# A change to a kernel

A Trainium2 kernel in raw Bass. Each change is traced through the code before it is run; then its result is given, and at the end why.

## The inputs

From the reference program:

~~~python
D_MODEL = 1024
BATCH = 1
SEQ = 512
DEPTH = 1
PLE_DIM = 256
EPS = 1e-6
GLA_HEADS = 4
GLA_DK = D_MODEL // 2 // GLA_HEADS
GLA_DV = D_MODEL // GLA_HEADS
GLA_RANK = 16
GLA_TAU = 16.0
GLA_CHUNK = 64
GLA_QK_W = GLA_HEADS * GLA_DK
GLA_V_W = GLA_HEADS * GLA_DV
ATT_GROUPS = ((128, 1), (512, 4), (2048, 16))
ATT_HEADS_PER_GROUP = 4
ATT_HEAD_DIM = 128
N_ATT_GROUPS = len(ATT_GROUPS)
N_ATT_HEADS = N_ATT_GROUPS * ATT_HEADS_PER_GROUP
ATT_W = ATT_HEADS_PER_GROUP * ATT_HEAD_DIM
ATT_BLOCK = 128
REL_BUCKETS = 32
REL_MAX_DIST = 2048
D_FF = 4 * D_MODEL
NEG_INF = -1e30
SPLIT_SIZES = (GLA_QK_W, GLA_QK_W, GLA_V_W, GLA_V_W, GLA_RANK,
               N_ATT_GROUPS * 3 * ATT_W, 2 * D_MODEL)
IN_COLS = sum(SPLIT_SIZES)
DEPTH_2 = 2
CHUNK = 64
A_HEADS = 4
A_WIDTH = D_MODEL
A_HEAD_DIM = A_WIDTH // A_HEADS
CONV_WIDTH = 4
B_HEADS = 8
B_WIDTH = D_MODEL
B_HEAD_DIM = B_WIDTH // B_HEADS
SB_BLOCK = 128
POOL_WINDOWS = (2, 4, 8, 16)
C_GROUPS = len(POOL_WINDOWS)
def setup_inputs(seed=0):
    out = dict(first_inputs(seed))
    for name, value in second_inputs(seed + 1).items():
        if name != "x":
            out[name + "_2"] = value
    return out
def setup_inputs(seed=0):
    import zlib
    import numpy as np
    out = dict(_drawn_inputs(seed))
    spreads = {}
    factors = {'ln1': 2.82,
     'b_a': 2.754,
     'gla_gn': 5.937,
     'ln3': 200.0,
     'post_norm_g_2': 2.889,
     'bias_i_2': 64.0,
     'head_norm_g_2': 4.201,
     'ln2': 7.067,
     'p': 3.075,
     'w_pp': 3.098,
     'w_pg': 4.45}
    for name, (base, spread) in spreads.items():
        noise = np.random.default_rng([zlib.crc32(name.encode()), seed]).standard_normal(out[name].shape)
        drawn = base * np.exp(spread * noise) if base else spread * noise
        out[name] = __import__('jax').numpy.asarray(drawn.astype(out[name].dtype))
    for name, factor in factors.items():
        out[name] = (out[name] * factor).astype(out[name].dtype)
    return out
~~~

## The kernel

This version passes the check below. Parts that the changes do not touch are left out, as marked.

~~~python
from contextlib import ExitStack
import numpy as np
import concourse.bass as bass
from concourse import mybir
F32 = mybir.dt.float32
F32R = mybir.dt.float32r
U32 = mybir.dt.uint32
ACT = mybir.ActivationFunctionType
ALU = mybir.AluOpType
AX = mybir.AxisListType.X
P = 128
SEQ = 512
MT = SEQ // P
D = 1024
KD = D // P
NCOL = 512
RING = 8
EPS = 1e-6
NEG = -1e30
GLA_HEADS, GLA_DK, GLA_DV, GLA_RANK, GLA_TAU, CHUNK = 4, 128, 256, 16, 16.0, 64
# ... lines 21 to 23 left out
REL_BUCKETS, REL_MAX_DIST = 32, 2048
D_FF, PLE = 4 * D, 256
LSTM_HEADS, LSTM_HD, CONV = 4, 256, 4
LO_AT = 32
# ... lines 28 to 35 left out
def bucket_one_hot():
    out = np.zeros((REL_BUCKETS + 1, sum(DIAG)), np.float32)
    half = REL_BUCKETS // 2
    for g, (window, dil) in enumerate(ATT_GROUPS):
        for e in range(DIAG[g]):
            steps = (2 * P - 1 - e) if g == 0 else (P - 1 - e)
            ok = 0 <= steps <= P if g < 2 else steps >= 0 and steps % 4 == 0
            row = REL_BUCKETS
            if ok:
# ... lines 45 to 47 left out
                row = dist if dist < half else min(far, REL_BUCKETS - 1)
# ... lines 49 to 62 left out
    def slab(name, w, col, row=0, rows=D, banks=MT):
        slabs.append(Slab(name, [w[row + k * P:row + (k + 1) * P, col:col + NCOL] for k in range(rows // P)], banks))
# ... lines 65 to 110 left out
    for at, name in enumerate(("lstm_k", "lstm_v")):
# ... lines 112 to 114 left out
    for at, name in enumerate(("lstm_o", "lstm_z")):
# ... lines 116 to 118 left out
        for at, name in enumerate(("sb_q", "sb_k", "sb_v")):
# ... lines 120 to 141 left out
    first = bank0 = used0 = 0
    filled = [0] * 4
    for at, s in enumerate(slabs):
        s.at, s.first, s.bank0, s.used0, s.end = at, first, bank0, used0, bank0 + s.banks
# ... lines 146 to 154 left out
def two_blocks(nc, W, out):
    slabs = plan_slabs(W)
    by_name = {}
# ... lines 158 to 162 left out
    with ctx:
        def sb(name, shape, dt=F32):
            return ctx.enter_context(nc.sbuf_tensor(name, shape, dt))
        def sem(name):
            return ctx.enter_context(nc.semaphore(name))
        w_raw = sb("w_raw", [P, RING, NCOL])
        w_hi = sb("w_hi", [P, RING, NCOL], F32R)
        w_lo = sb("w_lo", [P, RING, NCOL], F32R)
        act_hi = sb("act_hi", [P, KD, SEQ], F32R)
        act_lo = sb("act_lo", [P, KD, SEQ], F32R)
# ... lines 173 to 180 left out
        ident = sb("ident", [P, P])
# ... lines 182 to 186 left out
        sel = sb("sel", [LO_AT + LSTM_HEADS, LSTM_HEADS, P], F32R)
# ... lines 188 to 203 left out
        lstm_dec = sb("lstm_dec", [LSTM_HEADS, MT])
# ... lines 205 to 207 left out
        work = ctx.enter_context(nc.psum_tensor("work", [P, 4, 512], F32))
# ... lines 209 to 221 left out
        even_r_row, ones, even_diag = early[:, 0:SEQ], early[:, SEQ:SEQ + P], early[:, 2 * SEQ:3 * SEQ]
# ... lines 223 to 231 left out
        normed_x = {"ln1": view(4096, MT, D), "ln2": view(0, MT, D), "pre0": view(8192, MT, D), "pre1": view(18432, MT, D)}
# ... lines 233 to 235 left out
        gla_b, k_tok = view(10240, 4, SEQ), view(10240, 4, SEQ)
        gla_v = view(12288, MT, D)
        gla_state = view(16384, 2, GLA_HEADS, GLA_DV)
# ... lines 239 to 245 stand in the diff
        att_p = [view(4096, 4, 4 * KEYS[0]), view(8192, 4, 4 * KEYS[1]), view(10240, 4, 4 * KEYS[2])]
        att_q, att_k = view(12288, 4, SEQ), view(14336, 4, SEQ)
        att_v = [view(12288, MT, SEQ), view(14336, MT, SEQ), view(16384, MT, SEQ)]
# ... lines 249 to 260 left out
        row = {k: view(16400 + i * SEQ, SEQ)[0:LSTM_HEADS, :] for i, k in enumerate(
# ... lines 262 to 266 left out
        if_rows = view(16400 + 8 * SEQ, SEQ)[0:2 * LSTM_HEADS, :]
# ... lines 268 to 282 left out
        raw_loaded = [sem(f"raw_loaded{j}") for j in range(RING)]
        hi_ready, lo_ready = sem("hi_ready"), sem("lo_ready")
        block_used = sem("block_used")
        proj_full, proj_free = sem("proj_full"), sem("proj_free")
        act_hi_ready, act_ready = sem("act_hi_ready"), sem("act_ready")
        aux_hi_ready, aux_ready = sem("aux_hi_ready"), sem("aux_ready")
        turned = sem("turned")
        vec_step, act_step, pool_step = sem("vec_step"), sem("act_step"), sem("pool_step")
# ... lines 291 to 298 left out
        ones_ready, gla_a_copied = sem("ones_ready"), sem("gla_a_copied")
# ... lines 300 to 312 left out
        p_scaled, pt_full, pv_done, att_o_copied = sem("p_scaled"), sem("pt_full"), sem("pv_done"), sem("att_o_copied")
        pt_copied = [sem(f"pt_copied{g}") for g in range(3)]
        mix_ready = sem("mix_ready")
        squared = sem("squared")
# ... lines 317 to 322 stand in the diff
        inter_hi, parts_ready = sem("inter_hi"), sem("parts_ready")
        lstm_cols_full, lstm_cols_ready = sem("lstm_cols_full"), sem("lstm_cols_ready")
        conv_tap, conv_done, conv_silu = sem("conv_tap"), sem("conv_done"), sem("conv_silu")
        qk_full, neg_e_full, inter_full, lstm_kt_full = sem("qk_full"), sem("neg_e_full"), sem("inter_full"), sem("lstm_kt_full")
# ... lines 327 to 342 left out
        ACT_AT = counted([("ln1", 8), ("gla", 8), ("mix", 8), ("ln2", 8), ("ln3", 8), ("pre0", 8), ("yb", 8),
                          ("pre1", 8), ("mixa", 8)])
        AUX_AT = counted([("att", 4), ("mlp", 4 * (D_FF // NCOL)), ("p", 2), ("ya", 8), ("pool", 16), ("mixb", 8)])
        TURN_AT = counted([("ln1", 8), ("gla", 8), ("ln2", 8), ("p", 2), ("ln3", 8), ("pre0", 8), ("ya", 8), ("yb", 8),
                           ("pre1", 8)])
        SUMS_AT = counted([("ln3", 1), ("ln_f", 1)])
        ROOT_AT = counted([("ln1", MT), ("ln2", MT), ("ln3", 1), ("ln_f", 1), ("post0", MT), ("post1", MT)])
# ... lines 350 to 355 stand in the diff
            return XN_AT[name] + (MT * b + m if name == "pre0" else 2 * m + b) + 1
        def end(name, which=-1):
            return by_name[name][which].end
        def aux(tile):
            hi, lo = (aux0_hi, aux0_lo) if tile < 4 else (aux1_hi, aux1_lo)
            return hi[:, tile % 4, :], lo[:, tile % 4, :]
        def tile_of(pair):
            return {"act": lambda k: (act_hi[:, k, :], act_lo[:, k, :]), "aux0": aux, "aux1": lambda k: aux(k + 4),
                    "aux": aux}[pair]
        def wait_used(eng, block):
            s, j = block
            if s.own_end and j == s.n - 1:
                eng.wait_ge(out_full, MT)
            elif s.banks and j == s.n - 1:
                eng.wait_ge(proj_full, s.end)
            else:
                eng.wait_ge(block_used, s.used0 + j + 1)
# ... lines 373 to 392 left out
        def _(sp):
            def load(b, src):
                if b >= RING:
                    sp.wait_ge(lo_ready, b - RING + 1)
                sp.dma_start(w_raw[:, b % RING, :] if len(src.shape) == 2 else
                             w_raw[:, b % RING, :].rearrange("p (k c) -> p k c", c=P), src)\
                  .then_inc(raw_loaded[b % RING], 16)
# ... lines 400 to 426 left out
            while at < len(slabs):
                s = slabs[at]
                if s is first_up:
                    g0 = 2
                    with sp.Fori(0, LOOP_TURNS) as i:
                        b = s.first
                        for t in range(2):
                            for k in range(KD):
                                sp.wait_ge(lo_ready, i * LOOP_BLOCKS + (b - RING + 1))
                                sp.dma_start(w_raw[:, b % RING, :], W["w_mlp1"][
                                    k * P:(k + 1) * P, bass.ds(i * (2 * NCOL) + (g0 + t) * NCOL, NCOL)])\
                                  .then_inc(raw_loaded[b % RING], 16)
                                b += 1
                            for c in range(2):
                                for k in range(4):
                                    sp.wait_ge(lo_ready, i * LOOP_BLOCKS + (b - RING + 1))
                                    sp.dma_start(w_raw[:, b % RING, :], W["w_mlp2"][
                                        bass.ds(i * (2 * NCOL) + (g0 + t - 1) * NCOL + k * P, P),
                                        c * NCOL:(c + 1) * NCOL]).then_inc(raw_loaded[b % RING], 16)
# ... lines 446 to 458 left out
        def _(pool):
            steps = [0]
            def step(ins):
                steps[0] += 1
                ins.then_inc(pool_step, 1)
                pool.wait_ge(pool_step, steps[0])
# ... lines 465 to 489 left out
            with pool.Fori(0, n_blocks // RING) as turn:
                for slot in range(RING):
                    pool.wait_ge(hi_ready, turn * RING + (slot + 1))
                    rest(slot).then_inc(lo_ready, 1)
            for b in range(n_blocks - n_blocks % RING, n_blocks):
                pool.wait_ge(hi_ready, b + 1)
                rest(b % RING).then_inc(lo_ready, 1)
        @block.scalar
        def _(act):
            steps = [0]
            def step(ins):
                steps[0] += 1
                ins.then_inc(act_step, 1)
                act.wait_ge(act_step, steps[0])
            def w_hi_of(b):
                act.wait_ge(raw_loaded[b % RING], 16 * (b // RING + 1))
                if b >= RING:
                    wait_used(act, blocks[b - RING])
                act.copy(w_hi[:, b % RING, :], w_raw[:, b % RING, :]).then_inc(hi_ready, 1)
            prepared = [0]
            def prepare(end_):
                while prepared[0] < end_:
                    w_hi_of(prepared[0])
                    prepared[0] += 1
# ... lines 514 to 522 left out
            def fill_hi(pair, base, n, turn=None, gain=None, src=None, ready=None, after=0, k0=0, beside=None):
# ... lines 524 to 526 left out
                for k in range(k0, n):
                    hi, _ = tile(k)
                    if turn is not None:
                        act.wait_ge(turned, turn + k + 1)
                        if gain is None:
                            act.copy(hi, work[:, k % 4, :]).then_inc(sem_, 1)
# ... lines 533 to 535 left out
                    else:
                        act.wait_ge(ready[0], ready[1](k))
                        act.copy(hi, src[:, k, :]).then_inc(sem_, 1)
                    if beside and k >= 3:
                        prepare(beside.first + beside.n + k - 2)
            def head_roots(src):
                act.preload_act_table_set("sqrt_and_others")
                width = D // 4
# ... lines 544 to 619 left out
            (v0, v1), q0, k0 = by_name["gla_v"], by_name["gla_q"][0], by_name["gla_k"][0]
            def values_copied(i, s, m):
                act.copy(gla_v[:, m, i * NCOL:(i + 1) * NCOL], bank(s, m)).then_inc(proj_free, 1)
            for m in (0, 1):
                values_copied(0, v0, m)
            prepare(q0.first + 4)
# ... lines 626 to 631 stand in the diff
                for h in (2 * pair, 2 * pair + 1):
                    act.wait_ge(gate_full, h + 1)
                    ins = act.activation(gate_l1[:, h, :], work[:, h, :], ACT.Abs, bias=cols[:, BA + h:BA + h + 1])
# ... lines 635 to 638 left out
            for pair in range(2):
                heads = slice(2 * pair, 2 * pair + 2)
# ... lines 641 to 659 left out
            for h in range(GLA_HEADS):
                act.wait_ge(ktok_full, h + 1)
                act.copy(k_tok[:, h, :], work[:, h, :]).then_inc(ktok_ready, 1)
            act.preload_act_table_set("silu_and_others")
            def output_copied(m):
                for b in range(2):
                    act.wait_ge(gla_o_full, 2 * m + b + 1)
                    act.copy(gla_o[:, m, b * 512:(b + 1) * 512], work[:, b, :]).then_inc(gla_o_copied, 1)
# ... lines 668 to 686 left out
            for g in range(3):
# ... lines 688 to 690 left out
                for h in range(ATT_HEADS):
# ... lines 692 to 696 left out
                    act.copy(dst, src).then_inc(proj_free, 1)
# ... lines 698 to 707 left out
            def values(g):
                s = by_name[f"att_v{g}"][0]
                ahead(s)
                for m in range(MT):
                    act.copy(att_v[g][:, m, :], bank(s, m)).then_inc(proj_free, 1)
# ... lines 713 to 721 left out
            for h in range(ATT_HEADS):
# ... lines 723 to 725 left out
                act.copy(att_pt[0][:, 0:512], work[:, 0, :]).then_inc(pt_copied[0], 1)
                act.copy(att_pt[0][:, 512:7 * P], work[:, 1, 0:3 * P]).then_inc(pt_copied[0], 1)
# ... lines 728 to 781 left out
            with act.Fori(0, LOOP_TURNS) as i:
                b = s0.first
                def loop_hi(n):
                    nonlocal b
                    for _ in range(n):
                        act.wait_ge(raw_loaded[b % RING], i * (16 * LOOP_BLOCKS // RING) + 16 * (b // RING + 1))
# ... lines 788 to 798 left out
                        act.copy(w_hi[:, b % RING, :], w_raw[:, b % RING, :]).then_inc(hi_ready, 1)
# ... lines 800 to 849 left out
            q0 = by_name["lstm_q"][0]
# ... lines 851 to 891 left out
            k0, k1 = by_name["lstm_k"]
# ... lines 893 to 937 left out
            for hk in range(2 * LSTM_HEADS):
                act.wait_ge(lstm_upd_full, hk + 1)
                act.copy(lstm_c[:, hk, :], work[:, hk % 4, 0:LSTM_HD + 1]).then_inc(lstm_c_ready, 1)
# ... lines 941 to 976 left out
            def weights_copied(u):
# ... lines 978 to 981 left out
                act.copy(sb_at[:, u % 2, 0:nk], work[:, 2, 0:nk]).then_inc(sb_at_ready, 1)
# ... lines 983 to 1044 left out
            def pool_hi_of(n):
                act.wait_ge(pool_done, n + 1)
                act.copy(aux(n % 8)[0], pooled[:, n % 4, :]).then_inc(aux_hi_ready, 1)
            for g, s in enumerate(by_name["pool_in"]):
                ahead(s)
                for c in range(4):
                    if g:
                        act.wait_ge(pool_done, 4 * (g - 1) + c + 1)
                    act.copy(pool_raw[:, c, POOL_PAD:PADDED], bank(s, c)).then_inc(proj_free, 1)
# ... lines 1054 to 1089 left out
        def _(vec):
            steps = [0]
            def step(ins):
                steps[0] += 1
                ins.then_inc(vec_step, 1)
                vec.wait_ge(vec_step, steps[0])
# ... lines 1096 to 1098 left out
            def fill_lo(pair, base, n, turn=False, gain=None, src=None, k0=0):
                hi_sem, sem_ = (act_hi_ready, act_ready) if pair == "act" else (aux_hi_ready, aux_ready)
                for k in range(k0, n):
                    hi, lo = tile_of(pair)(k)
                    vec.wait_ge(hi_sem, base + k + 1)
                    v = work[:, k % 4, :] if turn else src[:, k, :]
                    if gain is None:
                        vec.tensor_tensor(lo, v, hi.bitcast(F32), ALU.subtract).then_inc(sem_, 1)
# ... lines 1107 to 1112 stand in the diff
            def token_sums(name):
                vec.wait_ge(sums_ready, SUMS_AT[name] + 1)
                vec.tensor_tensor(stat[:, ALL], stat[:, ALL], stat[:, MT:2 * MT], ALU.add).then_inc(sums_added, 1)
# ... lines 1116 to 1118 left out
            def second_scale(name, which=ALL):
                vec.wait_ge(root2_ready, SUMS2_AT[name] + which.start + 1)
                second = slice(MT + which.start, MT + which.stop)
                step(vec.reciprocal(rstd[:, second], root[:, second]))
            def add_to_x(s, i, m):
                xm = x[:, m, i * NCOL:(i + 1) * NCOL]
                vec.tensor_tensor(xm, xm, bank(s, m), ALU.add).then_inc(proj_free, 1)
# ... lines 1126 to 1130 left out
            def token_lo(name, m):
                for b in range(2):
                    k, t = slice(4 * b, 4 * b + 4), slice(m * P, (m + 1) * P)
                    vec.wait_ge(act_hi_ready, ACT_AT[name] + 2 * m + b + 1)
                    vec.tensor_tensor(act_lo[:, k, t], work[:, 2 * (m % 2) + b, :].rearrange("p (k t) -> p k t", t=P),
                                      act_hi[:, k, t].bitcast(F32), ALU.subtract).then_inc(act_ready, 1)
# ... lines 1137 to 1153 left out
                token_lo("ln1", m)
            vec.wait_ge(params_loaded, 16 * 12)
            step(vec.memset(rel_rows[REL_BUCKETS:REL_BUCKETS + 1, :], NEG))
# ... lines 1157 to 1179 stand in the diff
                heads = slice(2 * pair, 2 * pair + 2)
                vec.wait_ge(gate_l1_ready, pair + 1)
                for h in (2 * pair, 2 * pair + 1):
                    ins = vec.tensor_scalar(gate_min[:, h, :], work[:, h, :], cols[:, BA + h:BA + h + 1], 0.0, ALU.add, ALU.min)
                step(ins)
                step(vec.tensor_tensor(gate_min[:, heads, :], gate_min[:, heads, :], gate_l1[:, heads, :], ALU.subtract))
                for h in (2 * pair, 2 * pair + 1):
                    ins = vec.tensor_tensor_scan(gla_b[:, h, :], reset, gate_min[:, h, :], 0.0, ALU.mult, ALU.add)
# ... lines 1188 to 1190 left out
            vec.tensor_tensor(gate_l1.rearrange("p h (c t) -> p (h c) t", t=CHUNK),
                              b_chunks[:, :, CHUNK - 1:CHUNK].to_broadcast([P, GLA_HEADS * NCH, CHUNK]),
                              b_chunks, ALU.subtract).then_inc(gla_rest, 1)
# ... lines 1194 to 1229 left out
            for m in range(MT - 1):
                for h in range(GLA_HEADS):
# ... lines 1232 to 1237 left out
                    else:
                        vec.wait_ge(gla_state_ready, 4 * (m - 1) + h + 1)
                        vec.scalar_tensor_tensor(new, gla_state[:, m % 2, h, :], pair_decay[:, h, m:m + 1],
                                                 upd, ALU.mult, ALU.add).then_inc(gla_state_ready, 1)
# ... lines 1242 to 1295 left out
            vec.tensor_tensor(att_tmp[:], att_tmp[:], att_negmax[:], ALU.subtract).then_inc(lse_ready, 1)
# ... lines 1297 to 1337 left out
            def mixed(s, first):
                for c in range(4):
                    t, u = mix[:, first + c, :], mix[:, KD + first + c, :]
                    vec.wait_ge(proj_free, s.bank0 + c + 1)
                    vec.tensor_tensor(t, t, u, ALU.add).then_inc(mix_ready, 1)
# ... lines 1343 to 1371 left out
            def mlp_rest(full, n, par, n0):
                for c in range(4):
# ... lines 1374 to 1379 left out
                    hi, lo = aux(4 * par + c)
                    vec.tensor_tensor(lo, relu_sq[:, c % 2, :], hi.bitcast(F32), ALU.subtract).then_inc(aux_ready, 1)
            def mlp_add(full, i):
                for m in range(MT):
                    xm = x[:, m, i * NCOL:(i + 1) * NCOL]
                    vec.wait_ge(proj_full, full + (m + 1))
                    vec.tensor_tensor(xm, xm, proj[:, m, :], ALU.add).then_inc(proj_free, 1)
# ... lines 1387 to 1407 left out
            def embedded(i, m):
                s, n = by_name["ple_gate"][i], i * MT + m
                part = slice(i * NCOL, (i + 1) * NCOL)
# ... lines 1411 to 1413 left out
                vec.tensor_tensor(xm, xm, g_, ALU.add).then_inc(ple_done, 1)
                vec.wait_ge(ple_done, n + 1)
                vec.tensor_tensor(normed_x["pre0"][:, m, part], xm, even_row[:, part], ALU.mult).then_inc(x_normed, 1)
            def final_gain(i, m):
                part = slice(i * NCOL, (i + 1) * NCOL)
                vec.tensor_tensor(ple_pp[:, m, part], x[:, m, part], ln_f_row[:, part], ALU.mult).then_inc(x_gain_ready, 1)
# ... lines 1420 to 1438 left out
            step(vec.tensor_tensor(scale[:], stat[:, 2 * MT:3 * MT], stat[:, 3 * MT:4 * MT], ALU.add))
            vec.wait_ge(sums_added, SUMS_AT["ln_f"] + 1)
            vec.scalar_tensor_tensor(scale[:], stat[:, ALL], EPS, scale[:], ALU.mult, ALU.add).then_inc(scale_ready, 1)
            vec.wait_ge(root2_ready, 1)
            step(vec.reciprocal(even_r[:], root[:, MT:2 * MT]))
            for m in range(MT):
                ins = vec.tensor_scalar(even_diag[:, m * P:(m + 1) * P], ident[:], even_r[:, m:m + 1], None, ALU.mult)
            ins.then_inc(r_diag_ready, 1)
# ... lines 1447 to 1452 stand in the diff
            def raw_rows(n):
                s = (by_name["lstm_q"] + by_name["lstm_k"])[n]
                for c in range(4):
                    if n:
                        vec.wait_ge(conv_done, 4 * (n - 1) + c + 1)
                    vec.tensor_tensor(conv_raw[:, c, :], bank(s, c), even_r_row, ALU.mult).then_inc(proj_free, 1)
            def convolve(n, c):
                at, i = n // 2, n % 2
                s = (by_name["lstm_q"] + by_name["lstm_k"])[n]
                u, o_ = conv_raw[:, c, :], (lstm_q, lstm_k)[at][:, 4 * i + c, :]
                vec.wait_ge(proj_free, s.bank0 + c + 1)
                tap = [cols[:, CONV_AT + k * 16 + 8 * at + 4 * i + c:CONV_AT + k * 16 + 8 * at + 4 * i + c + 1]
                       for k in range(CONV)]
                vec.wait_ge(conv_tap, 4 * n + c + 1)
                for back in range(1, CONV):
                    ins = vec.scalar_tensor_tensor(o_[:, back:], u[:, 0:SEQ - back], tap[CONV - 1 - back], o_[:, back:],
                                                   ALU.mult, ALU.add)
                    if back < CONV - 1:
                        step(ins)
                ins.then_inc(conv_done, 1)
            raw_rows(0)
            convolve(0, 0)
# ... lines 1475 to 1481 stand in the diff
            vec.tensor_scalar(row["f"], row["f"], lstm_b[:, 1:2], None, ALU.add).then_inc(lstm_f_ready, 1)
            convolve(0, 3)
            vec.wait_ge(lstm_f_ready, 1)
            step(vec.tensor_scalar(row["min"], row["f"], 0.0, None, ALU.min))
            vec.wait_ge(lstm_l1, 1)
            step(vec.tensor_tensor(row["min"], row["min"], row["l1"], ALU.subtract))
            step(vec.tensor_tensor_scan(row["b"], lstm_reset[0:H, :], row["min"], 0.0, ALU.mult, ALU.add))
            step(vec.tensor_tensor(row["a"], row["i"], row["b"], ALU.subtract))
# ... lines 1490 to 1499 left out
            vec.scalar_tensor_tensor(parts["neg_e"][LO_AT:LO_END, :], row["e"], -1.0, parts["neg_e"][0:H, :].bitcast(F32),
                                     ALU.mult, ALU.subtract).then_inc(parts_ready, 1)
            vec.tensor_tensor(chunks("inter"), lstm_m[:, 0:MT].unsqueeze(2).to_broadcast([H, MT, P]), chunks("e"), ALU.subtract)
            vec.tensor_tensor(chunks("wa"), chunks("a"), e_last.to_broadcast([H, MT, P]), ALU.subtract)
            vec.tensor_tensor(row["emt"], row["b"], row["e"], ALU.add)
            vec.tensor_tensor(lstm_dec[:], lstm_m[:, 0:MT], e_last[:, :, 0], ALU.subtract).then_inc(lstm_rows, 1)
            for c in range(4):
                convolve(1, c)
            vec.wait_ge(inter_hi, 1)
# ... lines 1509 to 1521 stand in the diff
            va = lstm_v.rearrange("p m (h c) -> p m h c", h=H)
            vec.wait_ge(conv_done, 16)
            step(vec.memset(va[:, :, :, LSTM_HD:LSTM_HD + 1], 1.0))
            for h in range(H):
                vec.wait_ge(neg_e_full, h + 1)
                vec.tensor_tensor(lstm_w[:, h % 2, :].rearrange("p (m t) -> p m t", m=MT),
                                  work[:, 1, :].rearrange("p (m t) -> p m t", m=MT),
                                  upto_neg[:].unsqueeze(1).to_broadcast([P, MT, P]), ALU.add).then_inc(w_masked, 1)
# ... lines 1530 to 1547 left out
            vec.wait_ge(inter_full, H)
            step(vec.tensor_copy(sb_r_row[:], even_r_row))
            core = by_name["lstm_core"][0]
            for m in range(MT):
                for h in range(H):
# ... lines 1553 to 1561 left out
                    for hk in (2 * h, 2 * h + 1) if 0 < m < MT - 1 else ():
# ... lines 1563 to 1565 left out
                        vec.wait_ge(lstm_c_ready, max(2 * LSTM_HEADS, 8 * (m - 1) + hk + 1))
                        d = (hk // 2) * MT + m
                        vec.scalar_tensor_tensor(c_, c_, decay[:, d:d + 1], upd, ALU.mult, ALU.add).then_inc(lstm_c_ready, 1)
# ... lines 1569 to 1596 left out
            def terms(u):
# ... lines 1598 to 1606 left out
                vec.tensor_tensor(l_[:, own], l_[:, own], before_neg[:], ALU.add).then_inc(sb_t, 1)
# ... lines 1608 to 1643 left out
            def layer_out(name, first, second):
# ... lines 1645 to 1653 left out
                def added(s, i, m):
                    part = slice(i * NCOL, (i + 1) * NCOL)
                    vec.tensor_tensor(y[:, m, part], y[:, m, part], bank(s, m), ALU.add).then_inc(proj_free, 1)
                def summed(s, i, m):
                    part = slice(i * NCOL, (i + 1) * NCOL)
# ... lines 1659 to 1707 left out
            def pool_lo_of(n):
                vec.wait_ge(aux_hi_ready, AUX_AT["pool"] + n + 1)
                hi, lo = aux(n % 8)
                vec.tensor_tensor(lo, pooled[:, n % 4, :], hi.bitcast(F32), ALU.subtract).then_inc(aux_ready, 1)
# ... lines 1712 to 1717 left out
            for g, s in enumerate(by_name["pool_in"]):
# ... lines 1719 to 1721 left out
                for c in range(4):
# ... lines 1723 to 1733 left out
                    vec.scalar_tensor_tensor(pooled[:, n % 4, :], src[:, POOL_PAD:], 1.0 / w, raw[:, POOL_PAD:],
                                             ALU.mult, ALU.subtract).then_inc(pool_done, 1)
# ... lines 1736 to 1742 left out
        def _(pe):
            def three(out_, a_hi, a_lo, b_hi, b_lo, first, last):
                pe.matmul(out_, a_hi, b_hi, start=first, stop=False)
                pe.matmul(out_, a_hi, b_lo, start=False, stop=False)
                return pe.matmul(out_, a_lo, b_hi, start=False, stop=last)
            def natural(m):
                return slice(m * P, (m + 1) * P)
            def by_stride(z):
                return slice(z, SEQ, 4)
            def slab_block(s, j, kind, pair, k, tokens, wait_bank):
                slot = (s.first + j) % RING
                hi, lo = tile_of(pair)(k)
# ... lines 1755 to 1765 left out
            def slab(s, kind, pair="act", ready=None, tokens=natural, k0=0, before=None):
                for j in range(s.n):
                    if before:
                        before(j)
                    pe.wait_ge(lo_ready, s.first + j + 1)
                    if ready:
                        pe.wait_ge(ready[0], ready[1] + k0 + j + 1)
                    def wait_bank(c):
                        if s.need[c]:
                            pe.wait_ge(proj_free, s.need[c])
                    slab_block(s, j, kind, pair, k0 + j, tokens, wait_bank)
            def slab_by_banks(s, pair, groups, before=None, tokens_ready=None, more=False):
                assert [c for group in groups for c in group] == list(range(s.banks))
                for group in groups:
                    for j in range(s.n):
                        if before:
                            before(group[0], j)
                        if group is groups[0]:
                            pe.wait_ge(lo_ready, s.first + j + 1)
                        slot = (s.first + j) % RING
                        hi, lo = tile_of(pair)(j)
                        for c in group:
                            if j == 0 and s.need[c] and not more:
                                pe.wait_ge(proj_free, s.need[c])
                            if j == 0 and tokens_ready:
                                pe.wait_ge(act_ready, ACT_AT[tokens_ready] + 2 * (c + 1))
# ... lines 1792 to 1799 left out
            def features_by_half(s, name, before):
                for half in range(2):
                    t = slice(half * 2 * P, (half + 1) * 2 * P)
                    for j in range(s.n):
                        before(half, j)
                        if half == 0:
                            pe.wait_ge(lo_ready, s.first + j + 1)
                        if j == 0:
                            pe.wait_ge(act_ready, ACT_AT[name] + 4 * (half + 1))
                        slot = (s.first + j) % RING
# ... lines 1810 to 1819 left out
            def turn_tokens(name, m):
                for b in range(2):
                    pe.wait_ge(x_normed, normed_count(name, m, b))
                    if m >= 2:
                        pe.wait_ge(act_ready, ACT_AT[name] + 2 * (m - 2) + b + 1)
# ... lines 1825 to 1828 left out
            def slabs_of(name, kind, pair="act", ready=None, skip=0):
                ss = by_name[name][skip:]
                s0 = ss[0]
                assert s0.n == RING
# ... lines 1833 to 1836 left out
                with pe.Fori(0, len(ss)) as i:
                    for j in range(s0.n):
                        pe.wait_ge(lo_ready, i * s0.n + (s0.first + j + 1))
                        slab_block(s0, j, kind, pair, j, natural,
# ... lines 1841 to 1853 stand in the diff
                    pe.wait_ge(ready_sem, base + k - 3)
                for m in range(MT):
                    ins = pe.transpose(work[:, k % 4, m * P:(m + 1) * P], src[:, m, k * P:(k + 1) * P], ident[:])
                ins.then_inc(turned, 1)
            def ahead_of(tile):
                def before(k):
                    for t in range(0 if k == 0 else k + 2, min(k + 3, KD)):
                        tile(t)
                return before
            def turn(src, ready_sem, base):
                return ahead_of(lambda k: turn_tile(src, k, ready_sem, base))
            def early_tiles(name, at):
                def before(c, j):
# ... lines 1867 to 1869 left out
            def late_tiles(name, at):
                def before(half, j):
# ... lines 1872 to 1887 left out
            slab_by_banks(v0, "act", TWO_BY_TWO, before=early_tiles("ln1", [None, None, (0, 3), (0, 5)]), tokens_ready="ln1")
            pe.wait_ge(consts_ready, 2)
            pe.wait_ge(params_loaded, 16 * 12)
            pe.transpose(work[:, 3, 0:CONV_AT], rows1[0:CONV_AT, :], ident[0:CONV_AT, 0:CONV_AT])
            pe.transpose(work[:, 3, P:P + 64], rows2[0:64, :], ident[0:64, 0:64]).then_inc(cols_full, 1)
            a_slab = by_name["gla_a"][0]
            narrow_slab(a_slab, work[:, 0, :])
            def gates(j):
# ... lines 1896 to 1902 stand in the diff
            slab(by_name["gla_q"][0], "features", before=gates)
            slab(by_name["gla_k"][0], "features")
            pe.wait_ge(gate_done, 2)
# ... lines 1906 to 1917 left out
            def gla_r_block(s, j):
                pe.wait_ge(lo_ready, s.first + j + 1)
                slab_block(s, j, "tokens", "act", j, natural, lambda c: pe.wait_ge(proj_free, s.need[c]))
# ... lines 1921 to 2030 left out
            for u in range(12):
                if u + 1 < 12:
                    probs_turned(u + 1)
                for s, j in probs_beside[u]:
                    pe.wait_ge(lo_ready, s.first + j + 1)
                    slab_block(s, j, "features", "act", j, natural, lambda c: pe.wait_ge(proj_free, s.need[c]))
# ... lines 2037 to 2056 left out
            with pe.Fori(0, LOOP_TURNS) as i:
                for at, s in enumerate(LOOP_SLABS):
                    t = at // 3
                    for j in range(s.n):
                        pe.wait_ge(lo_ready, i * LOOP_BLOCKS + (s.first + j + 1))
                        if at % 3:
                            pe.wait_ge(aux_ready, i * 8 + (AUX_AT["mlp"] + 4 * (1 + t) + j + 1))
                        slab_block(s, j, "tokens" if at % 3 else "features", f"aux{(1 + t) % 2}" if at % 3 else "act", j,
                                   natural, lambda c: pe.wait_ge(proj_free, i * LOOP_BANKS + s.need[c]))
# ... lines 2066 to 2085 left out
            def last_tiles(half, j):
                if half == 0 and j in (3, 6):
                    turn_tokens("pre0", 2 + (3, 6).index(j))
                elif (half, j) == (1, 6):
                    pe.wait_ge(r_diag_ready, 1)
                    for m in range(MT):
                        ins = pe.matmul(work[:, 0, natural(m)], ones, even_diag[:, natural(m)], start=True, stop=True)
                    ins.then_inc(r_row_full, 1)
            features_by_half(by_name["lstm_q"][0], "pre0", last_tiles)
            narrow_slab(by_name["lstm_if"][0], work[:, 1, :])
            slab(by_name["lstm_q"][1], "features")
# ... lines 2097 to 2112 stand in the diff
                    slab_block(s, j, kind, "act", j, natural, lambda c: pe.wait_ge(proj_free, s.need[c]))
            blocks_beside(heads_beside[0], "tokens")
            pe.wait_ge(lstm_cols_ready, 2)
            pe.wait_ge(parts_ready, 2)
            for h in range(H):
# ... lines 2118 to 2127 left out
                pe.matmul(work[:, 1, :], sel[:, h, :], parts["neg_e"][:], start=True, stop=True).then_inc(neg_e_full, 1)
                if h:
                    pe.wait_ge(q_inter, h)
                pe.matmul(work[:, 2, :], sel[:, h, :], parts["inter"][:], start=True, stop=True).then_inc(inter_full, 1)
# ... lines 2132 to 2143 left out
            pe.wait_ge(s_ready, H)
            pe.wait_ge(lstm_kt_ready, 2 * H)
            for m in range(MT):
# ... lines 2147 to 2150 left out
                if m == 0:
                    ins.then_inc(proj_full, LSTM_HEADS)
# ... lines 2153 to 2200 left out
            for i in range(SB_STEPS + 1):
# ... lines 2202 to 2208 left out
                for s, j in beside[i]:
                    pe.wait_ge(lo_ready, s.first + j + 1)
# ... lines 2211 to 2218 left out
            slab(by_name["even_out1"][0], "tokens", ready=ready_act("yb"),
                 before=ahead_of(lambda k: turn_tile(sb_o, k, act_ready, ACT_AT["yb"]) if k >= 2 else None))
# ... lines 2221 to 2230 left out
            def out_slab(s, pair, banks, free=None, ready=None, more=False):
                for j in range(s.n):
                    pe.wait_ge(lo_ready, s.first + j + 1)
                    if ready:
                        pe.wait_ge(ready[0], ready[1] + j + 1)
                    slot = (s.first + j) % RING
                    hi, lo = tile_of(pair)(j)
# ... lines 2238 to 2277 left out
~~~

## The check

Each version is built for the chip and then run in the instruction-level simulator with its race detector on. The run must end, and the outputs must be finite and agree with the reference within bounds. A version can fail by a data race, a semaphore race, a deadlock, NaN or inf, wrong values, a read of memory that it has not written, or a refusal by the build. The simulator fills memory that was never written with NaN and refuses most reads of bytes that still belong to an earlier tile.

## Change 1, to the kernel above

~~~diff
--- before.py
+++ after.py
@@ -239,7 +239,7 @@
         q_pair, k_own = view(20480, 4, SEQ), view(3072, GLA_HEADS, MT, CHUNK)
         reset, w_a2 = view(18432, SEQ), view(18944, SEQ)
         gla_att = view(18432, 4, SEQ)
-        STACK = 2 * LO_AT + GLA_RANK
+        STACK = 3 * LO_AT + GLA_RANK
         w_a2_parts, gla_a_parts = [nc.alloc_sbuf_tensor_at(name, [STACK, SEQ], F32R, offset=arena_at + 4 * at)
                                    for name, at in (("w_a2_parts", 3072), ("gla_a_parts", 3584))]
         bias = [view(20480, 4, KEYS[0]), view(21504, 4, KEYS[1]), view(22016, 4, KEYS[2])]
@@ -317,6 +317,7 @@
         ple_loaded, ple_done = sem("ple_loaded"), sem("ple_done")
         ln2_row_loaded, gate_scale_ready = sem("ln2_row_loaded"), sem("gate_scale_ready")
         r_diag_ready, r_row_full, even_gain_ready = sem("r_diag_ready"), sem("r_row_full"), sem("even_gain_ready")
+        narrow_ready, parts_cleared, gla_a_rounded = sem("narrow_ready"), sem("parts_cleared"), sem("gla_a_rounded")
         lstm_if_copied, lstm_f_moved = sem("lstm_if_copied"), sem("lstm_f_moved")
         lstm_f_ready, lstm_l1 = sem("lstm_f_ready"), sem("lstm_l1")
         lstm_rows, lstm_exps = sem("lstm_rows"), sem("lstm_exps")
@@ -350,6 +351,7 @@
         ALL = slice(0, MT)
         def tile(m):
             return slice(m, m + 1)
+        NARROW_AT = {"gla_a": 0, "lstm_if": 2}
         SUMS2_AT = {"pre0": 0, "pre1": 1}
         XN_AT = counted([("ln1", 8), ("ln2", 8), ("pre0", 8), ("pre1", 8)])
         def normed_count(name, m, b):
@@ -626,6 +628,12 @@
             for m in (2, 3):
                 values_copied(0, v0, m)
             act.preload_act_table_set("natural_log_exp_and_others")
+            prepare(q0.first + 6)
+            act.wait_ge(parts_cleared, 1)
+            wait_used(act, (by_name["gla_a"][0], by_name["gla_a"][0].n - 1))
+            act.copy(gla_a_parts[3 * LO_AT:STACK, :], work[LO_AT:LO_AT + GLA_RANK, 0, :]).then_inc(gla_a_copied, 1)
+            act.wait_ge(gla_a_rounded, 1)
+            act.copy(gla_a_parts[2 * LO_AT:2 * LO_AT + GLA_RANK, :], gla_a_parts[0:GLA_RANK, :].bitcast(F32)).then_inc(gla_a_copied, 1)
             prepare(q0.first + KD)
             for pair in range(2):
                 heads = slice(2 * pair, 2 * pair + 2)
@@ -1107,6 +1115,13 @@
                     else:
                         vec.scalar_tensor_tensor(lo, v, cols[:, gain + k:gain + k + 1], hi.bitcast(F32),
                                                  ALU.mult, ALU.subtract).then_inc(sem_, 1)
+            def narrow_stacked(name, width):
+                s = by_name[name][0]
+                for j in range(s.n):
+                    vec.wait_ge(lo_ready, s.first + j + 1)
+                    slot = (s.first + j) % RING
+                    hi, lo = (w[:, slot, :].rearrange("p (k c) -> p k c", c=P) for w in (w_hi, w_lo))
+                    vec.tensor_copy(hi[:, :, LO_AT:LO_AT + width], lo[:, :, 0:width].bitcast(F32)).then_inc(narrow_ready, 1)
             def head_scales(n):
                 vec.wait_ge(head_root_ready, n)
                 step(vec.reciprocal(rstd[:], root[:]))
@@ -1157,23 +1172,26 @@
             vec.tensor_copy(rel_rep[0:REL_BUCKETS + 1, :].rearrange("b (c r) -> b c r", r=REPS),
                             rel_rows[0:REL_BUCKETS + 1, :].unsqueeze(2).to_broadcast([REL_BUCKETS + 1, 3 * ATT_HEADS, REPS]))\
                .then_inc(rel_ready, 1)
+            step(vec.memset(reset, 1.0))
+            step(vec.memset(reset.rearrange("p (c t) -> p c t", t=CHUNK)[:, :, 0:1], 0.0))
+            LO, HI2, HI3 = (slice(i * LO_AT, i * LO_AT + GLA_RANK) for i in (1, 2, 3))
+            for part in (w_a2_parts, gla_a_parts):
+                ins = vec.tensor_copy(part[:], reset[0:STACK, 0:1].to_broadcast([STACK, SEQ]))
+            ins.then_inc(parts_cleared, 1)
+            vec.wait_ge(parts_cleared, 1)
+            vec.tensor_copy(w_a2_parts[LO, :], w_a2[0:GLA_RANK, :])
+            vec.tensor_copy(w_a2_parts[HI3, :], w_a2[0:GLA_RANK, :])
+            step(vec.tensor_copy(w_a2_parts[0:GLA_RANK, :], w_a2[0:GLA_RANK, :]))
+            step(vec.tensor_tensor(w_a2_parts[HI2, :], w_a2[0:GLA_RANK, :], w_a2_parts[0:GLA_RANK, :].bitcast(F32), ALU.subtract))
+            narrow_stacked("gla_a", GLA_RANK)
             vec.wait_ge(cols_full, 1)
             vec.tensor_copy(cols[:, 0:CONV_AT], work[:, 3, 0:CONV_AT])
             vec.tensor_copy(cols[:, CONV_AT:CONV_AT + 64], work[:, 3, P:P + 64]).then_inc(cols_ready, 1)
             vec.wait_ge(cols_ready, 1)
-            step(vec.memset(reset, 1.0))
-            step(vec.memset(reset.rearrange("p (c t) -> p c t", t=CHUNK)[:, :, 0:1], 0.0))
-            LO, HI2 = slice(LO_AT, LO_AT + GLA_RANK), slice(2 * LO_AT, STACK)
-            for part in (w_a2_parts, gla_a_parts):
-                ins = vec.tensor_copy(part[:], reset[0:STACK, 0:1].to_broadcast([STACK, SEQ]))
-            step(ins)
-            vec.tensor_copy(w_a2_parts[LO, :], w_a2[0:GLA_RANK, :])
-            step(vec.tensor_copy(w_a2_parts[0:GLA_RANK, :], w_a2[0:GLA_RANK, :]))
-            step(vec.tensor_tensor(w_a2_parts[HI2, :], w_a2[0:GLA_RANK, :], w_a2_parts[0:GLA_RANK, :].bitcast(F32), ALU.subtract))
             wait_used(vec, (by_name["gla_a"][0], by_name["gla_a"][0].n - 1))
             a_ = work[0:GLA_RANK, 0, :]
-            step(vec.tensor_copy(gla_a_parts[0:GLA_RANK, :], a_))
-            vec.tensor_copy(gla_a_parts[HI2, :], a_).then_inc(gla_a_copied, 1)
+            vec.tensor_copy(gla_a_parts[0:GLA_RANK, :], a_).then_inc(gla_a_rounded, 1)
+            vec.wait_ge(gla_a_rounded, 1)
             vec.tensor_tensor(gla_a_parts[LO, :], a_, gla_a_parts[0:GLA_RANK, :].bitcast(F32), ALU.subtract)\
                .then_inc(gla_a_copied, 1)
             for pair in range(2):
@@ -1447,6 +1465,8 @@
             step(token_scale("ln_f"))
             for m in range(MT):
                 vec.tensor_scalar(x[:, m, :], ple_pp[:, m, :], rstd[:, m:m + 1], None, ALU.mult).then_inc(x_final, 1)
+                if m == 1:
+                    narrow_stacked("lstm_if", 2 * LSTM_HEADS)
             vec.wait_ge(r_row_full, 1)
             step(vec.tensor_copy(even_r_row, work[:, 0, :]))
             H = LSTM_HEADS
@@ -1475,7 +1495,9 @@
             convolve(0, 1)
             s = by_name["lstm_if"][0]
             wait_used(vec, (s, s.n - 1))
-            step(vec.tensor_tensor(if_rows, work[0:2 * H, 1, :], even_r_row[0:2 * H, :], ALU.mult))
+            step(vec.tensor_copy(if_rows, work[LO_AT:LO_AT + 2 * H, 1, :]))
+            step(vec.tensor_tensor(if_rows, work[0:2 * H, 1, :], if_rows, ALU.add))
+            step(vec.tensor_tensor(if_rows, if_rows, even_r_row[0:2 * H, :], ALU.mult))
             vec.tensor_scalar(row["i"], if_rows[0:H], lstm_b[:, 0:1], None, ALU.add).then_inc(lstm_if_copied, 1)
             convolve(0, 2)
             vec.wait_ge(lstm_f_moved, 16)
@@ -1509,13 +1531,13 @@
             vec.tensor_tensor(parts["inter"][LO_AT:LO_END, :], row["inter"], parts["inter"][0:H, :].bitcast(F32), ALU.subtract)\
                .then_inc(parts_ready, 1)
             raw_rows(2)
+            for c in range(4):
+                convolve(2, c)
             vec.wait_ge(lstm_cols_full, 1)
             vec.tensor_copy(lstm_cols[:], work[:, 0, 0:48]).then_inc(lstm_cols_ready, 1)
             vec.wait_ge(lstm_cols_full, 2)
             vec.tensor_copy(decay[:, 0:MT * H], work[:, 1, 0:MT * H]).then_inc(lstm_cols_ready, 1)
             vec.wait_ge(lstm_cols_ready, 2)
-            for c in range(4):
-                convolve(2, c)
             raw_rows(3)
             for c in range(4):
                 convolve(3, c)
@@ -1841,13 +1863,13 @@
                                    lambda c: pe.wait_ge(proj_free, i * 4 + (s0.bank0 + c - 3)))
             def narrow_slab(s, bank_):
                 for j in range(s.n):
-                    pe.wait_ge(lo_ready, s.first + j + 1)
+                    pe.wait_ge(narrow_ready, NARROW_AT[s.name] + j + 1)
                     slot = (s.first + j) % RING
                     for kk in range(4):
                         k = 4 * j + kk
                         f = slice(kk * P, (kk + 1) * P)
-                        ins = three(bank_, w_hi[:, slot, f], w_lo[:, slot, f], act_hi[:, k, :], act_lo[:, k, :],
-                                    k == 0, k == KD - 1)
+                        pe.matmul(bank_, w_hi[:, slot, f], act_hi[:, k, :], start=(k == 0), stop=False)
+                        ins = pe.matmul(bank_, w_hi[:, slot, f], act_lo[:, k, :], start=False, stop=(k == KD - 1))
                     ins.then_inc(block_used, 1)
             def turn_tile(src, k, ready_sem, base):
                 if k >= 4:
@@ -1896,7 +1918,7 @@
                 if j != 1:
                     return
                 pe.wait_ge(cols_ready, 1)
-                pe.wait_ge(gla_a_copied, 2)
+                pe.wait_ge(gla_a_copied, 3)
                 for h in range(GLA_HEADS):
                     pe.matmul(work[:, h, :], w_a2_parts[:, h * P:(h + 1) * P], gla_a_parts[:], start=True, stop=True)\
                       .then_inc(gate_full, 1)
@@ -2097,16 +2119,19 @@
             H = LSTM_HEADS
             k0, k1 = by_name["lstm_k"]
             slab(k0, "features")
-            pe.wait_ge(lstm_exps, 4)
-            pe.wait_ge(act_ready, ACT_AT["pre0"] + KD)
-            for at, r in enumerate(("a", "wa", "emt")):
-                for m in range(MT):
-                    ins = pe.transpose(work[:, 0, 16 * at + 4 * m:16 * at + 4 * m + 4], row[r][:, natural(m)], ident[0:H, 0:H])
-            ins.then_inc(lstm_cols_full, 1)
-            for h in range(H):
-                ins = pe.matmul(work[:, 1, h * MT:(h + 1) * MT], sel[0:H, h, :].bitcast(F32), lstm_dec[:], start=True, stop=True)
-            ins.then_inc(lstm_cols_full, 1)
-            slab(k1, "features")
+            def rows_turned(j):
+                if j != 2:
+                    return
+                pe.wait_ge(lstm_exps, 4)
+                pe.wait_ge(act_ready, ACT_AT["pre0"] + KD)
+                for at, r in enumerate(("a", "wa", "emt")):
+                    for m in range(MT):
+                        ins = pe.transpose(work[:, 0, 16 * at + 4 * m:16 * at + 4 * m + 4], row[r][:, natural(m)], ident[0:H, 0:H])
+                ins.then_inc(lstm_cols_full, 1)
+                for h in range(H):
+                    ins = pe.matmul(work[:, 1, h * MT:(h + 1) * MT], sel[0:H, h, :].bitcast(F32), lstm_dec[:], start=True, stop=True)
+                ins.then_inc(lstm_cols_full, 1)
+            slab(k1, "features", before=rows_turned)
             def blocks_beside(todo, kind):
                 for s, j in todo:
                     pe.wait_ge(lo_ready, s.first + j + 1)
~~~

### Trace

1. The diff, in order.
- `STACK` goes from 80 to 112 rows for `w_a2_parts` and `gla_a_parts`.
- New semaphores `narrow_ready`, `parts_cleared`, `gla_a_rounded`; `NARROW_AT` is 0 and 2.
- Scalar: `prepare(q0.first + 6)`, then two copies into `gla_a_parts` rows 96:112 and 64:80.
- Vector: `narrow_stacked` writes columns 32 onward of `w_hi` from `w_lo`; the clears and `w_a2` splits move ahead of the `cols_full` wait; row 0:16 of `gla_a_parts` now signals `gla_a_rounded`.
- Vector, LSTM: `narrow_stacked("lstm_if", 8)` after the second `x_final`; `if_rows` becomes the sum of two PSUM strips; `convolve(2, c)` moves ahead of the `lstm_cols` copies.
- Tensor: `narrow_slab` waits `narrow_ready` and issues two matmuls per k; the gates wait for 3; the row transposes move to `j == 2` of k1.

2. Arithmetic of the narrow slab. Formerly three products per k went into rows 0:16. Now columns 0:16 of the weight are hi and columns 32:48 are lo. `pe.matmul(bank_, w_hi[:, slot, f], act_hi...)` and the `act_lo` one give hi·(act) in rows 0:16 and lo·(act) in rows 32:48. The total gains a lo·lo term, so it is no less exact. `start=(k == 0)` is true on one matmul only (j=0, kk=0); the last, k=7, has `stop`. `narrow_slab` covers k = 4j+kk up to 7, so n=2, which agrees with `NARROW_AT["lstm_if"] = 2`.

3. Is the stack algebra complete? `w_a2_parts` rows are hi (0), hi (32), w−hi (64), hi (96). `gla_a_parts` rows are hi(a) (0), a−hi (32), hi(a) (64) and the lo strip (96). The product is hi·hi + hi·a_lo + w_lo·hi(a) + hi·strip. That is the required sum, without double counting. The gap rows 16:32, 48:64 and 80:96 come from `reset[0:STACK, 0:1]`, set to 0.0 by the second memset, which is stepped before it is read. No row of the 112 is unwritten.

4. Can the vector write to `w_hi` race? The chain is scalar `hi_ready`, pool's rest then `lo_ready`, then `vec.wait_ge(lo_ready, s.first + j + 1)`. Pool has finished reading `w_hi` and writing `w_lo` by that count. The tensor engine waits `narrow_ready`, raised by the copy itself. The next writer of the slot, `w_hi_of(b)`, waits `wait_used(act, blocks[b - RING])`, raised by the last matmul of the block. Pool's next write to `w_lo` follows that `hi_ready`. Each pair is ordered.

5. The `narrow_ready` counts: 1, 2 for gla_a, 3, 4 for lstm_if, all from the vector engine in program order. The waits are 1, 2, 3, 4. One incrementing engine, so no ambiguity.

6. `gla_a_copied`: scalar adds two, vector adds one, and the wait is for 3, which is the full total. The order in which they arrive is immaterial. `parts_cleared` and `gla_a_rounded` have one increment each.

7. Do the `gla_a_parts` writers conflict? Scalar's 96:112 write follows `act.wait_ge(parts_cleared, 1)`; its 64:80 write follows `gla_a_rounded`, so it reads finished rows 0:16. Vector's write to 0:16 follows its own wait on `parts_cleared`. The signal sits on the second clear, while the first clears `w_a2_parts`; the Trainium skill says VectorE's queue is strict FIFO, and that the next operation does not start until the pipe empties unless it is unheld. Both clears start at partition 0 in and out, so hold is not the guarantee; but the clear's 512 columns precede a further full 512-column clear whose completion is awaited, and the queue takes them in order. The splits cannot overtake that.

8. PSUM bank 0: vector reads `work[0:16, 0, :]` while scalar may read `work[32:48, 0, :]`. Is that a bank conflict? The skill's PSUM page makes the collision unit bank × 32-partition quadrant, and different quadrants of one bank measured clean. Rows 0:16 are quadrant 0, rows 32:48 quadrant 1. Both readers wait for the last gla_a block, so the matmul writes are over, and the gates overwrite bank 0 only at count 3. Closed on that page.

9. Operand legality. The strips start at partitions 0, 32, 64 or 96, each with 16 or 8 rows. `tensor_tensor(if_rows, work[0:2*H, 1, :], if_rows, ADD)` has one PSUM input; the preceding `tensor_copy` has brought the other strip to SBUF under a `step`. No two SBUF inputs start in different quadrants. K=112 is within 128. Column bytes of the stacks are unchanged.

10. Deadlock at gla_a. Scalar's `prepare(q0.first + 4)` comes before its new waits. If gla_a lies between v0 and q0 (the plan is left out), these are blocks 8, 9, q0 10 to 17; `+6` reaches block 15, which needs v0's last block, already finished. Vector's `narrow_stacked` precedes its `cols_full` wait and needs only `lo_ready` 10. The tensor engine then runs gla_a, vector and scalar finish the stack, and gates at `j == 1` proceed. `prepare(q0.first + KD)` for blocks 16, 17 needs gla_a used, which scalar has just awaited. No cycle.

11. Removed protection: the clears no longer follow `cols_ready`. That wait also stood behind the tensor engine's reads of `rows1` and `rows2`; where those lie is left out. `w_a2` is covered by `vec.wait_ge(params_loaded, 16 * 12)`, which still comes earlier. `ln1`'s normalised tile is at 4096 to 8192, beside the stacks at 3072 to 4096 and clear of `reset` at 18432. Nothing printed overlaps.

12. lstm_if: can vector stall in `narrow_stacked`? Its blocks need scalar and the tensor engine to have passed early blocks of `lstm_q[0]`. The tensor engine's last vector demand there is `r_diag_ready` at (1, 6), raised before `x_final`. Pre0 tokens come from `x_normed` in `embedded`, also earlier in the vector stream. Scalar's preparing lines there are left out; a cycle would need scalar to await `raw_rows(0)` first, and nothing printed shows that.

13. The move of the transposes. k1 `j = 0` needs banks freed by `raw_rows(2)`, which precedes every `lstm_cols_full` wait in vector. At `j == 2`, `lstm_exps` 4 depends on `lstm_rows`, issued earlier still. Vector's `convolve(2, c)` needs `conv_tap` 9 to 12; scalar's place for those is left out, but they follow `raw_rows(2)`. `lstm_cols_ready` 2 is still awaited before `raw_rows(3)`, which needs k1 complete, after the transposes. Bank 1's lstm_if strips were read before `lstm_rows`, hence before `lstm_exps`. No cycle in what is printed.

14. Weighing: every printed new access has a closing wait. The riskiest is the vector write into `w_hi` between pool and the tensor engine, closed by `pe.wait_ge(narrow_ready, NARROW_AT[s.name] + j + 1)`. The remaining risk is scalar's unseen order around `lstm_if` and `conv_tap`, and the unseen place of `rows1`. The forecast is a pass.

Verdict before the run: it passes the check (chance of passing: 77 in 100).

### Result

The version passed the check. It also gave the right result on a Trainium2 chip.

## Why change 1 passed

A near version failed with a data race:

~~~text
PsumBankConflict: PSUM bank conflict (core 0): Activation READ(work) and the earlier DVE READ(work) both use PSUM bank 4, partitions 0-31, and nothing orders them: the earlier instruction is DVE instruction #37 and engine Activation is only synchronized with DVE instructions through #34.
Prior Instruction I-4962 : DVE TensorCopy wait:S[block_used]>=9 out=[dt.float32r@gla_a_parts_54_set:[[512, 16], [1, 512]]] in=[dt.float32@work_set:[[2048, 16], [1, 512]]]  update:S[vec_step]++1
Current Instruction I-1612 : ACT TensorCopy wait:S[block_used]>=9 out=[dt.float32r@gla_a_parts_54_set+32768:[[512, 16], [1, 512]]] in=[dt.float32@work_set:[[2048, 16], [1, 512]]]  update:S[gla_a_copied]++1
~~~

From that version to this one:

~~~diff
--- before.py
+++ after.py
@@ -318,5 +318,5 @@
         ln2_row_loaded, gate_scale_ready = sem("ln2_row_loaded"), sem("gate_scale_ready")
         r_diag_ready, r_row_full, even_gain_ready = sem("r_diag_ready"), sem("r_row_full"), sem("even_gain_ready")
-        narrow_ready, parts_cleared = sem("narrow_ready"), sem("parts_cleared")
+        narrow_ready, parts_cleared, gla_a_rounded = sem("narrow_ready"), sem("parts_cleared"), sem("gla_a_rounded")
         lstm_if_copied, lstm_f_moved = sem("lstm_if_copied"), sem("lstm_f_moved")
         lstm_f_ready, lstm_l1 = sem("lstm_f_ready"), sem("lstm_l1")
@@ -632,6 +632,7 @@
             act.wait_ge(parts_cleared, 1)
             wait_used(act, (by_name["gla_a"][0], by_name["gla_a"][0].n - 1))
-            act.copy(gla_a_parts[2 * LO_AT:2 * LO_AT + GLA_RANK, :], work[0:GLA_RANK, 0, :]).then_inc(gla_a_copied, 1)
             act.copy(gla_a_parts[3 * LO_AT:STACK, :], work[LO_AT:LO_AT + GLA_RANK, 0, :]).then_inc(gla_a_copied, 1)
+            act.wait_ge(gla_a_rounded, 1)
+            act.copy(gla_a_parts[2 * LO_AT:2 * LO_AT + GLA_RANK, :], gla_a_parts[0:GLA_RANK, :].bitcast(F32)).then_inc(gla_a_copied, 1)
             prepare(q0.first + KD)
             for pair in range(2):
@@ -1190,5 +1191,6 @@
             wait_used(vec, (by_name["gla_a"][0], by_name["gla_a"][0].n - 1))
             a_ = work[0:GLA_RANK, 0, :]
-            step(vec.tensor_copy(gla_a_parts[0:GLA_RANK, :], a_))
+            vec.tensor_copy(gla_a_parts[0:GLA_RANK, :], a_).then_inc(gla_a_rounded, 1)
+            vec.wait_ge(gla_a_rounded, 1)
             vec.tensor_tensor(gla_a_parts[LO, :], a_, gla_a_parts[0:GLA_RANK, :].bitcast(F32), ALU.subtract)\
                .then_inc(gla_a_copied, 1)
~~~

The weakest place is the evacuation of the gla_a product, where two engines read `work` bank 0 once the last gla_a block is done. The deciding rule is in the Trainium skill's PSUM page and in the message: two engines may not use one bank in the same 32-partition quadrant unordered, and two reads count.

In the near version the scalar engine filled rows 64:80 by `act.copy(gla_a_parts[2 * LO_AT:...], work[0:GLA_RANK, 0, :])` (I-1612; its output offset 32768 is 64 rows of 512). The vector engine's copy of the same `work` rows (I-4962) raised only `vec_step`. Both waited for `block_used` 9, and nothing ordered one against the other: PSUM bank 4, partitions 0-31.

Here the scalar engine waits `act.wait_ge(gla_a_rounded, 1)` and takes rows 64:80 from `gla_a_parts[0:GLA_RANK, :].bitcast(F32)`, in SBUF. The vector copy that writes those rows raises `gla_a_rounded`. The scalar engine's only PSUM read left in this evacuation is `work[LO_AT:LO_AT + GLA_RANK, 0, :]`, partitions 32-47, a different quadrant from both vector reads. This version passed on the chip too; no chip run of the near version is shown, though the page measured read-against-read collisions on trn2.

The trace in hindsight. The forecast was right. Step 8 decided it, with step 7 for the SBUF source: the vector engine reads quadrant 0, the scalar engine quadrant 1, and rows 64:80 come from finished rows 0:16. One sentence is too wide: step 11's "Nothing printed overlaps". The printed `k_own` at 3072 spans 4 × 4 × 64 = 1024 columns, exactly those of the two stacks, and `gla_att` starts at 18432 with `reset`; only the order of their uses, which is left out, keeps them apart. The message's `block_used` 9 fits step 10's assumed order, in which seven of v0's eight blocks and both gla_a blocks count there. Step 14 named the `w_hi` write as riskiest, whereas the near version failed at step 8's place. Steps 10, 11, 12 and 13 rested partly on left-out lines: the slab plan, the place of `rows1` and `rows2`, and the scalar engine's order around `lstm_if`, `lstm_exps` and `conv_tap`. The pass settles their deadlock and overlap doubts for this check.

To carry over. When a change lets a second engine help empty a PSUM bank, list every read by bank and 32-partition quadrant. Two unordered reads by two engines in one quadrant of a bank conflict, so check that the second engine has its own quadrant, waits for the first engine's read, or reads an SBUF copy behind a semaphore.
